# A change to a kernel

A Trainium2 kernel in raw Bass. Each change is traced through the code before it is run; then its result is given, and at the end why.

## The inputs

From the reference program:

~~~python
D_MODEL = 1024
BATCH = 1
SEQ = 1024
DEPTH = 1
DEC_BATCH = 1
DEC_SEQ = 32
PAST_LEN = 1024
CHUNK = 64
N_HEADS = 16
N_KV_HEADS = 4
HEAD_DIM = 64
GROUP = N_HEADS // N_KV_HEADS
WINDOW = 128
N_BACK_CHUNKS = WINDOW // CHUNK
D_ATTN = N_HEADS * HEAD_DIM
D_KV = N_KV_HEADS * HEAD_DIM
D_LRU = D_MODEL
N_LRU_BLOCKS = 16
LRU_BLOCK = D_LRU // N_LRU_BLOCKS
LRU_C = 8.0
LRU_CONV_W = 4
D_FF = 3 * D_MODEL
FFN_CONV_W = 3
N_BRANCH = 2
D_IN = 2 * D_LRU + D_ATTN + 2 * D_KV + N_BRANCH * D_MODEL
IN_SPLITS = [D_LRU, 2 * D_LRU, 2 * D_LRU + D_ATTN, 2 * D_LRU + D_ATTN + D_KV, 2 * D_LRU + D_ATTN + 2 * D_KV]
EPS = 1e-6
NEG = -1e30
kernel_name = "hawk_swa_sink_convffn_stream"
~~~

The reference program's inputs, by name, type and shape:

~~~text
x_prompt: float32 [1, 1024, 1024]
x_sample: float32 [1, 32, 1024]
state_lru_conv: float32 [1, 1, 3, 1024]
state_lru_h: float32 [1, 1, 1024]
cache_k: float32 [1, 1, 128, 4, 64]
cache_v: float32 [1, 1, 128, 4, 64]
state_ffn_conv: float32 [1, 1, 2, 3072]
g_mix: float32 [1, 1024]
w_in: float32 [1, 1024, 5632]
b_gate: float32 [1, 2048]
w_lru_conv: float32 [1, 4, 1024]
b_lru_conv: float32 [1, 1024]
w_lru_a: float32 [1, 16, 64, 64]
b_lru_a: float32 [1, 1024]
w_lru_i: float32 [1, 16, 64, 64]
b_lru_i: float32 [1, 1024]
lru_lambda: float32 [1, 1024]
g_q: float32 [1, 64]
g_k: float32 [1, 64]
attn_sink: float32 [1, 16]
w_br_lru: float32 [1, 1024, 1024]
w_br_attn: float32 [1, 1024, 1024]
w_out: float32 [1, 1024, 1024]
g_ffn: float32 [1, 1024]
w_up: float32 [1, 1024, 6144]
w_ffn_conv: float32 [1, 3, 3072]
b_ffn_conv: float32 [1, 3072]
w_down: float32 [1, 3072, 1024]
~~~

## The kernel

This version passes the check below. Parts that the changes do not touch are left out, as marked.

~~~python
from contextlib import ExitStack
import concourse.bass as bass
import numpy as np
from concourse import mybir
F32 = mybir.dt.float32
F32R = mybir.dt.float32r
ACT = mybir.ActivationFunctionType
ALU = mybir.AluOpType
AXX = mybir.AxisListType.X
P = 128
DM, SEQ, DSEQ, PAD = 1024, 1024, 32, 4
NH, NKV, HD, CHUNK, WIN = 16, 4, 64, 64, 128
DFF = 3 * DM
KT = DM // P
FT = DFF // P
SMP = SEQ + PAD
T = SMP + DSEQ
CHUNKS = [(0, 354), (354, 354), (708, 352)]
# ... lines 19 to 21 left out
ATT_PAIRS = 3
PAIR_G1 = 2 * ATT_PAIRS
PAIR_R = PAIR_G1 + KT
PAIR_G0 = PAIR_R + KT
PAIR_O = PAIR_G0 + KT
PAIR_F = PAIR_O + KT // 2
FFN_PARTS = FT // KT
PAIRS_PER_PART = KT + KT // 2
# ... lines 30 to 42 stand in the diff
X_END = X_DVE["F"] + FFN_PARTS * DOWN
Y_END = Y_DVE["F"] + FFN_PARTS * (UP + DOWN)
VEC = {}
_at = 0
for _name, _n in (("bg_lru", KT), ("bg_att", KT), ("conv_w", 4 * KT), ("conv_b", KT), ("b_a", KT), ("b_i", KT), ("lam", KT),
# ... lines 48 to 52 left out
class Count:
    def __init__(self, sem):
        self.sem, self.n, self.turns = sem, 0, []
    def inc(self, ins):
        ins.then_inc(self.sem, 1)
# ... lines 58 to 69 left out
def build(nc, xT, W, wab, vecs, mats, kc, vc, yT, o_lconv, o_h, o_fconv, o_kp, o_ks, o_vp, o_vs):
    ctx = ExitStack()
    with ctx:
        def sem(name):
            return ctx.enter_context(nc.semaphore(name))
# ... lines 75 to 83 left out
        def sb(name, shape, dt=F32, at=None):
            return place(name, shape, dt, at)[0]
        FULL = [P, KT, T]
        x_hi, _ = place("x_hi", FULL, F32R)
        x_lo, _ = place("x_lo", FULL, F32R)
        c_hi, at_c = place("c_hi", FULL, F32R)
        d_lo, at_d = place("d_lo", FULL, F32R)
        act_lo, at_e = place("act_lo", FULL, F32R)
        resid = sb("resid", FULL, F32, at_c)
        sqsum = sb("sqsum", FULL, F32, at_d)
        merged = sb("merged", FULL, F32, at_e)
# ... lines 95 to 104 left out
        for s in range(2):
# ... lines 106 to 108 left out
            w_hi.append(sb(f"w_hi{s}", [P, DM], F32R))
        vec = sb("vec", [P, NVEC])
        mat = sb("mat", [P, 3, P])
        ident, ones, bones = mat[:, 0, :], mat[:, 1, :], mat[:, 2, :]
        halfb = sb("halfb", [P, 4 * KT])
        lamc = sb("lamc", [P, 2, KT])
        lam_t = sb("lam_t", [P, 5, KT])
        st_lconv = sb("st_lconv", [P, KT, 2, LRU_HIST])
        st_h = sb("st_h", [P, KT, 2])
        st_fconv = sb("st_fconv", [P, FT, 2, FFN_HIST])
        negsink = sb("negsink", [P, 12])
# ... lines 120 to 125 stand in the diff
        U = sb("U", [P, LRU_HIST + T], F32, tr)
        base[0] += gates_bytes
        FA = sb("FA", [P, T])
        FI = sb("FI", [P, T])
        FS = sb("FS", [P, T])
        XC = [sb(f"XC{i}", [P, 354]) for i in range(3)]
        wabs = sb("wabs", [P, 2, P])
        at = [tr]
        def ta(name, shape):
            size = 4 * int(np.prod(shape[1:]))
            t = sb(name, shape, F32, at[0])
# ... lines 137 to 149 left out
        GV = [ta(f"GV{i}", [P, 354]) for i in range(3)]
        at = [tr]
        nacc = ta("nacc", [P, T])
# ... lines 153 to 155 left out
        ntmp = [ta(f"ntmp{i}", [P, 354]) for i in range(4)]
        bankpair = [ctx.enter_context(nc.psum_tensor(f"banks{b}", [P, 2, 512], F32)) for b in range(4)]
        bank = [bankpair[b // 2][:, b % 2, :] for b in range(8)]
        XB, YB = bank[0:3], bank[3:6]
# ... lines 160 to 165 left out
        def row(t, k, c0, cn):
            if isinstance(k, int):
                return t[:, k, c0:c0 + cn]
            return t[:, bass.ds(k, 1), c0:c0 + cn].rearrange("p a n -> p (a n)")
        def cols(c0, n):
            return slice(c0, c0 + n) if isinstance(c0, int) else bass.ds(c0, n)
        s_vec = sem("tables_loaded")
        s_x = [sem(f"x_loaded{k}") for k in range(KT)]
        s_cache = sem("cache_loaded")
        s_xres = [sem(f"residual_x_loaded{k}") for k in range(2)]
        s_wab = sem("lru_gate_weights_loaded")
        wx_loaded, wy_loaded = sem("wx_loaded"), sem("wy_loaded")
        wx_ready, wy_ready = sem("wx_ready"), sem("wy_ready")
        w_hi_done = sem("w_hi_done")
        x_done, y_done = sem("x_done"), sem("y_done")
        x_act, y_act = sem("x_freed_by_act"), sem("y_freed_by_act")
        x_dve, y_dve = sem("x_freed_by_dve"), sem("y_freed_by_dve")
        act_c, dve_c = sem("act_chain"), sem("dve_chain")
# ... lines 184 to 189 stand in the diff
            sem(f"att_{x}") for x in ("staged", "scores", "stats", "exp", "normalised", "transposed", "p_copied",
                                      "v_copied", "out", "hi", "lo"))
        r_u, r_fix, r_x0, r_xc, r_ps, r_tanh, r_sqa, r_om, r_root, r_h, r_gelu, r_z, r_hi, r_lo = (
            sem(f"lru_{x}") for x in ("u", "history", "x0", "xc", "psum", "tanh", "a_squared", "one_minus_a2", "root", "h",
                                      "gelu", "z", "hi", "lo"))
        m_mrg, m_hi, m_lo = sem("merged"), sem("merged_hi"), sem("merged_lo")
        f_fix, f_c0, f_conv, f_gelu, f_hi, f_lo = (
            sem(f"ffn_{x}") for x in ("history", "c0", "conv", "gelu", "hi", "lo"))
        s_out = sem("outputs_stored")
        s_own = [sem(f"own_{x}") for x in ("pool", "pe", "act")]
        block = ctx.enter_context(nc.Block())
        NB = NC + 1
        STG = 3 * NC + 5
        GEN = NC - 4
        @block.sync
        def _(sp):
            for k in range(KT):
                sp.dma_start(resid[:, k, :], xT[k]).then_inc(s_x[k], 16)
# ... lines 208 to 212 left out
            sp.wait_ge(n_acc, KT)
            sp.dma_start(kcs[:, :, :], kc).then_inc(s_cache, 16)
            sp.dma_start(vcs[:, :, :], vc).then_inc(s_cache, 16)
            with sp.Fori(0, NPAIR - 1) as i:
                for s, (done, loaded) in enumerate(((x_done, wx_loaded), (y_done, wy_loaded))):
                    sp.wait_ge(done, i * 3 + 3)
                    sp.dma_start(w_raw[s][:, :], W[bass.ds(i * 2 + (2 + s), 1)].rearrange("a p n -> (a p) n")).then_inc(loaded, 16)
            sp.wait_ge(r_lo, START + 3 * KT)
# ... lines 221 to 224 left out
            for k in range(KT):
                sp.wait_ge(x_dve if k % 2 == 0 else y_dve, (X_END if k % 2 == 0 else Y_END) - 3 * (KT // 2 - 1 - k // 2))
                sp.dma_start(yT[k], resid[:, k, :]).then_inc(s_out, 16)
            sp.wait_ge(s_out, 16 * (8 + 3 + KT))
        @block.gpsimd
        def _(pool):
            def split(p):
                for s, (loaded, ready) in enumerate(((wx_loaded, wx_ready), (wy_loaded, wy_ready))):
                    pool.wait_ge(loaded, p * 16 + 16)
                    if not isinstance(p, int):
                        pool.sem_inc(s_own[0], 1)
# ... lines 236 to 241 stand in the diff
                nc.gpsimd.tensor_copy(qs[s][:, :, :], qT[:, :, cols(q0, CHUNK)]).then_inc(a_stg, 1)
                nc.gpsimd.tensor_copy(ks[s][:, 0:keys], kG[:, cols(k0, keys)]).then_inc(a_stg, 1)
                if b is not None:
                    pool.wait_ge(a_T, b - 1)
# ... lines 246 to 252 stand in the diff
                pool.wait_ge(y_act, 3 * (p0 + ATT_PAIRS))
                if a:
                    pool.wait_ge(a_O, B0)
                stage(None, 0, 0, 0, CHUNK)
                stage(None, 1, CHUNK, 0, 2 * CHUNK)
                with pool.Fori(0, (NC - 2) // 2) as i:
                    for s in range(2):
                        stage(i * 2 + (B0 + 2 + s), s, i * (2 * CHUNK) + (2 + s) * CHUNK, i * (2 * CHUNK) + s * CHUNK, 3 * CHUNK)
                pool.wait_ge(a_T, B0 + NC - 1)
                pool.wait_ge(s_cache, 32)
                nc.gpsimd.tensor_copy(qs[0][:, 0:2, :].rearrange("p a b -> p (a b)").rearrange("p (a b) -> p a b", b=DSEQ),
                                      qT[:, :, SMP:T]).then_inc(a_stg, 1)
                nc.gpsimd.tensor_scalar(ks[0][:, 0:WIN], kcs[:, a, :], V("g_q"), 0.0, ALU.mult, ALU.add).then_inc(a_stg, 1)
# ... lines 266 to 273 stand in the diff
                cc, cn = CHUNKS[n]
                for k in range(KT):
                    if before is not None:
                        before(k)
                    for j, (w, x) in enumerate(((w_hi, hi), (w_hi, lo), (w_lo, hi))):
                        last = nc.tensor.matmul(bank[3 * s + n][:, 0:cn], w[s][:, k * P:(k + 1) * P], x[:, k, cc:cc + cn],
                                                start=(k == 0 and j == 0), stop=(k == KT - 1 and j == 2))
                last.then_inc(x_done if s == 0 else y_done, 1)
            def tile(s, i, p0, hi, lo, free=None, freed=None, before=None, after=None):
                pe.wait_ge(wx_ready if s == 0 else wy_ready, i + (p0 + 1))
                for n, (c0, cn) in enumerate(CHUNKS):
                    if free is not None:
                        pe.wait_ge(free, freed + (n - 2))
                    chunk(s, n, hi, lo, None if before is None else lambda k: before(n, k))
                    if after is not None:
                        after(n)
            def loop_tiles(p0, trips, hix, lox, hiy, loy, fx, x0, fy, y0):
                with pe.Fori(0, trips) as i:
                    tile(0, i, p0, hix, lox, fx, i * 3 + x0)
                    tile(1, i, p0, hiy, loy, fy, i * 3 + y0)
            def last_row(sem_, value):
                def before(n, k):
                    if k == KT - 1:
                        pe.wait_ge(sem_, value + (n + 1))
# ... lines 298 to 308 stand in the diff
                last.then_inc(n_ps, 1)
                for b, (n, off) in enumerate(NORM_BLOCKS):
                    if b % 3 == 0:
                        pe.wait_ge(n_dg, 3 * which + n + 1)
                    last = nc.tensor.matmul(bank[5 + n][:, off:off + P], ones, dg[:, b, :], start=True, stop=True)
# ... lines 314 to 317 left out
            for a in range(2):
                p0, B0, G0 = ATT_PAIRS * a, NB * a, STG * a
# ... lines 320 to 323 left out
                pe.wait_ge(x_act, 3 * (p0 + 1))
# ... lines 325 to 351 left out
                def transposes(b, s, keys, units, staged):
                    groups = groups_of(keys)
# ... lines 354 to 363 left out
                def product(b, keys, units):
                    groups = groups_of(keys)
# ... lines 366 to 385 left out
                transposes(B0 + NC - 2, 0, 3 * CHUNK, 2, G0 + 3 * NC - 3)
                pe.wait_ge(a_stg, G0 + STG - 2)
# ... lines 388 to 390 left out
                last.then_inc(a_S, 1)
                product(B0 + NC - 2, 3 * CHUNK, 2)
                transposes(B0 + NC - 1, 1, 3 * CHUNK, 2, G0 + 3 * NC)
                product(B0 + NC - 1, 3 * CHUNK, 2)
# ... lines 395 to 410 stand in the diff
                lru_gates(j, 0)
# ... lines 412 to 425 stand in the diff
            with pe.Fori(0, FFN_PARTS) as f:
                pe.wait_ge(x_dve, f * DOWN + X_DVE["F"])
                pe.sem_inc(s_own[1], 1)
                with pe.Fori(0, KT) as j:
                    pair = f * PAIRS_PER_PART + j
                    tile(0, pair, PAIR_F, x_hi, x_lo, x_act, f * UP + j * 3 + X_ACT["F"], before=normed(1))
                    tile(1, pair, PAIR_F, x_hi, x_lo, y_dve, f * (UP + DOWN) + j * 3 + Y_DVE["F"])
                pe.wait_ge(f_lo, f * (3 * KT) + 3 * (KT - 1))
                pe.wait_ge(x_act, f * UP + (X_ACT["F"] + UP))
                pe.sem_inc(s_own[1], 1)
                with pe.Fori(0, KT // 2) as j:
                    pair = f * PAIRS_PER_PART + j
                    tile(0, pair, PAIR_F + KT, act_hi, act_lo, x_dve, f * DOWN + j * 3 + X_DVE["F"],
                         before=last_row(f_lo, f * (3 * KT) + 3 * (KT - 1)))
                    tile(1, pair, PAIR_F + KT, act_hi, act_lo, y_dve, f * (UP + DOWN) + j * 3 + (Y_DVE["F"] + UP))
        @block.scalar
        def _(act):
            A = nc.scalar.activation
            def wait(sem_, value):
# ... lines 445 to 450 stand in the diff
                    with act.Fori(0, 2) as i:
                        for h in range(4):
                            wait(n_f32, i * 4 + (KT * (3 * which + n) + h + 1))
                            A(row(x_hi, i * 4 + h, c0, cn), ntmp[h][:, 0:cn], ACT.Copy).then_inc(n_hi, 1)
            act.sem_inc(r_tanh, START)
            for k in range(KT):
                act.wait_ge(s_x[k], 16)
                A(merged[:, k, :], resid[:, k, :], ACT.Square).then_inc(n_sq, 1)
            act.wait_ge(s_eps, 1)
            norm(0)
# ... lines 461 to 463 left out
            A(lam_t[:, 0, :], V("lam", 0, KT), ACT.Abs).then_inc(act_c, 1)
            act.wait_ge(act_c, 1)
            A(lam_t[:, 1, :], lam_t[:, 0, :], ACT.Exp, scale=-1.0).then_inc(s_exp_lam, 1)
            for a in range(2):
                p0, B0 = ATT_PAIRS * a, NB * a
                if a:
                    act.wait_ge(s_out, 16 * 4)
                for n, (c0, cn) in enumerate(CHUNKS):
                    act.wait_ge(x_done, 3 * p0 + n + 1)
                    A(kN[:, c0:c0 + cn], bank[n][:, 0:cn], ACT.Copy)
                    A(kG[:, c0:c0 + cn], bank[n][:, 0:cn], ACT.Square).then_inc(x_act, 1)
                for n, (c0, cn) in enumerate(CHUNKS):
                    act.wait_ge(y_done, 3 * p0 + n + 1)
                    A(vT[:, c0:c0 + cn], bank[3 + n][:, 0:cn], ACT.Copy).then_inc(y_act, 1)
                for n, (c0, cn) in enumerate(CHUNKS):
                    act.wait_ge(k_ps, 3 * a + n + 1)
                    A(nrs[:, c0:c0 + cn], bank[6 + n % 2][:, 0:cn], ACT.Sqrt, bias=epsc[:, 0:1], scale=1.0 / HD).then_inc(k_rt, 1)
                with act.Fori(0, ATT_PAIRS - 1) as i:
                    for s, (done, free) in enumerate(((x_done, x_act), (y_done, y_act))):
                        for n, (c0, cn) in enumerate(CHUNKS):
                            wait(done, i * 3 + (3 * p0 + 3 + n + 1))
                            A(row(qT, i * 2 + s, c0, cn), bank[3 * s + n][:, 0:cn], ACT.Copy).then_inc(free, 1)
                        wait(free, i * 3 + (3 * p0 + 6))
                        A(q2[:, 0:NC, bass.ds(i * (2 * CHUNK) + s * CHUNK, CHUNK)],
                          row(qT, i * 2 + s, 0, SEQ).rearrange("p (c n) -> p c n", n=CHUNK), ACT.Square)
                        A(q2[:, NC, bass.ds(i * (2 * DSEQ) + s * DSEQ, DSEQ)], row(qT, i * 2 + s, SMP, DSEQ), ACT.Square).then_inc(q_sq, 1)
                act.wait_ge(q_ps, a + 1)
                A(rq[:, :], bank[7][:, 0:4 * NC + 2], ACT.Sqrt, bias=epsc[:, 1:2]).then_inc(q_rt, 1)
                act.wait_ge(k_rdy, a + 1)
                act.wait_ge(y_act, 3 * (p0 + 1))
                act.dma_start(o_kp[a], kN[:, SEQ - WIN:SEQ]).then_inc(s_out, 16)
                act.dma_start(o_ks[a], kN[:, SMP:T]).then_inc(s_out, 16)
                act.dma_start(o_vp[a], vT[:, SEQ - WIN:SEQ]).then_inc(s_out, 16)
                act.dma_start(o_vs[a], vT[:, SMP:T]).then_inc(s_out, 16)
                def exps(b, s, keys, nu):
# ... lines 499 to 501 left out
                    for v in range(nu):
                        b_, c_ = (2 * s + v // 2, v % 2 * 192) if nu == 4 else (v, 0)
                        last = A(pr[s][:, v, 0:keys], bank[b_][:, c_:c_ + keys], ACT.Exp,
                                 bias=sm[:, 2, v:v + 1], scale=sm[:, 1, v:v + 1], accum_out=sm[:, 5, v:v + 1])
                    last.then_inc(a_exp, 1)
                def evac(b, keys, nu):
# ... lines 508 to 510 left out
                    A(pt[0][0:kn, 0:nu * P], bank[4][0:kn, 0:nu * P], ACT.Copy).then_inc(a_ev, 1)
                def hi(b, c0, cn):
                    wait(a_O, b + 1)
# ... lines 514 to 521 left out
                with act.Fori(0, GEN // 2) as i:
# ... lines 523 to 525 left out
                        exps(i * 2 + (B0 + 4 + s), s, 3 * CHUNK, 4)
                evac(B0 + NC - 2, 3 * CHUNK, 4)
                hi(B0 + NC - 2, SEQ - 2 * CHUNK, CHUNK)
                exps(B0 + NC, 0, WIN + DSEQ, 2)
                evac(B0 + NC - 1, 3 * CHUNK, 4)
# ... lines 531 to 543 stand in the diff
            def lru_u(j):
                for n, (c0, cn) in enumerate(CHUNKS):
                    wait(x_done, j * 3 + (3 * PAIR_R + n + 1))
                    A(U[:, LRU_HIST + c0:LRU_HIST + c0 + cn], bank[n][:, 0:cn], ACT.Copy).then_inc(x_act, 1)
            def lru_x0(j):
                wait(r_fix, j + 1)
                for n, (c0, cn) in enumerate(CHUNKS):
                    A(XC[n][:, 0:cn], U[:, LRU_HIST + c0:LRU_HIST + c0 + cn], ACT.Identity,
                      bias=VD("conv_b", j), scale=VD("conv_w", j * 4 + 3)).then_inc(r_x0, 1)
            def lru_decay(j):
                for n, (c0, cn) in enumerate(CHUNKS):
                    ck = slice(c0, c0 + cn)
                    wait(r_ps, j * 3 + (n + 1))
                    A(FA[:, ck], bank[6][:, 0:cn], ACT.Tanh, bias=halfb[:, cols(j + 2 * KT, 1)], scale=0.5)
                    A(FI[:, ck], bank[7][:, 0:cn], ACT.Tanh, bias=halfb[:, cols(j + 3 * KT, 1)], scale=0.5).then_inc(r_tanh, 1)
                    wait(r_tanh, j * 3 + (START + n + 1))
                    A(row(resid, j, c0, cn), FA[:, ck], ACT.Tanh, bias=lamc[:, 0, cols(j, 1)], scale=lamc[:, 0, cols(j, 1)])
                    A(FA[:, ck], FA[:, ck], ACT.Exp, bias=lamc[:, 1, cols(j, 1)], scale=lamc[:, 1, cols(j, 1)]).then_inc(act_c, 1)
                    wait(act_c, j * 3 + (n + 2))
                    A(FS[:, ck], FA[:, ck], ACT.Square).then_inc(r_sqa, 1)
            def lru_root(j):
                act.wait_ge(r_om, j * 3 + 3)
                A(FS[:, :], FS[:, :], ACT.Sqrt, scale=0.25).then_inc(r_root, 1)
            def lru_gelu(j):
                for n, (c0, cn) in enumerate(CHUNKS):
                    wait(y_done, j * 3 + (3 * PAIR_R + n + 1))
                    A(row(sqsum, j, c0, cn), bank[3 + n][:, 0:cn], ACT.Gelu_apprx_tanh).then_inc(y_act, 1)
            def lru_hi(j):
                for n, (c0, cn) in enumerate(CHUNKS):
                    wait(r_z, j * 3 + (n + 1))
                    A(row(c_hi, j, c0, cn), FA[:, c0:c0 + cn], ACT.Copy).then_inc(r_hi, 1)
            load_wab(0)
            act.wait_ge(y_dve, Y_DVE["G0"])
# ... lines 577 to 580 left out
            with act.Fori(0, KT - 1) as j:
                wait(r_xc, j * 3 + 3)
                lru_u(j + 1)
                wait(r_lo, j * 3 + START)
                lru_decay(j)
                load_wab(j + 1)
                lru_root(j)
                lru_x0(j + 1)
                lru_gelu(j + 1)
                lru_hi(j)
            act.wait_ge(r_lo, START + 3 * (KT - 1))
# ... lines 592 to 598 stand in the diff
            for n, (c0, cn) in enumerate(CHUNKS):
                act.wait_ge(m_mrg, 3 * (KT - 1) + n + 1)
                A(row(x_hi, KT - 1, c0, cn), row(merged, KT - 1, c0, cn), ACT.Copy, scale=0.5).then_inc(m_hi, 1)
            act.wait_ge(y_done, 3 * PAIR_O)
            for h in range(2):
                kk = slice(h * KT // 2, (h + 1) * KT // 2)
                act.dma_start(sqsum[:, kk, :], xT[kk].rearrange("k p n -> p k n")).then_inc(s_xres[h], 16)
# ... lines 606 to 613 stand in the diff
                    p3 = f * (3 * PAIRS_PER_PART) + j * 3
                    used = f * (UP + DOWN) + j * 3 + Y_DVE["F"]
                    ft = f * KT + j
                    for n, (c0, cn) in enumerate(CHUNKS):
                        act.wait_ge(x_done, p3 + (3 * PAIR_F + n + 1))
                        A(GB[:, FFN_HIST + c0:FFN_HIST + c0 + cn], bank[n][:, 0:cn], ACT.Copy).then_inc(x_act, 1)
                    wait(f_fix, ft + 1)
                    for n, (c0, cn) in enumerate(CHUNKS):
                        wait(y_dve, used + (n - 2))
                        A(GC[n][:, 0:cn], GB[:, FFN_HIST + c0:FFN_HIST + c0 + cn], ACT.Identity,
                          bias=VD("fconv_b", ft), scale=VD("fconv_w", ft * 3 + 2)).then_inc(f_c0, 1)
                    for n, (c0, cn) in enumerate(CHUNKS):
                        wait(f_conv, ft * 3 + (n + 1))
                        A(GC[n][:, 0:cn], GC[n][:, 0:cn], ACT.Gelu_apprx_tanh).then_inc(f_gelu, 1)
                    for n, (c0, cn) in enumerate(CHUNKS):
                        wait(y_dve, used + (n + 1))
                        A(row(act_hi, j, c0, cn), GV[n][:, 0:cn], ACT.Copy).then_inc(f_hi, 1)
        @block.vector
        def _(dve):
# ... lines 633 to 637 left out
            def norm(which):
                g = "g_ffn" if which else "g_mix"
                root, y, m, t = (nst[:, i, :] for i in range(4))
                dve.wait_ge(n_rt, which + 1)
                link(D.reciprocal(y, root))
                D.tensor_scalar(m, bank[7][:, 0:2 * len(NORM_BLOCKS)], -0.5 / DM, -0.5 * EPS, ALU.mult, ALU.add)
                link(D.tensor_tensor(t, y, y, ALU.mult))
                link(D.tensor_tensor(t, t, m, ALU.mult))
                link(D.scalar_tensor_tensor(y, t, 1.5, y, ALU.add, ALU.mult))
                for b, (n, off) in enumerate(NORM_BLOCKS):
                    last = D.tensor_scalar(dg[:, b, :], ident, y[:, 2 * b:2 * b + 1], None, ALU.mult)
                    if b % 3 == 2:
                        last.then_inc(n_dg, 1)
# ... lines 651 to 670 stand in the diff
            dve.sem_inc(r_lo, START)
            D.memset(epsc[:, 0:1], EPS)
            D.memset(epsc[:, 1:2], HD * EPS).then_inc(s_eps, 1)
            link(D.memset(nacc[:, :], 0.0))
            for k in range(KT):
                dve.wait_ge(n_sq, k + 1)
                if k:
                    dve.wait_ge(n_acc, k)
                D.tensor_tensor(nacc[:, :], nacc[:, :], merged[:, k, :], ALU.add).then_inc(n_acc, 1)
            norm(0)
# ... lines 681 to 694 left out
            D.tensor_scalar(lamc[:, 1, :], ac, -4.0, None, ALU.mult).then_inc(s_lamc, 1)
            link(D.tensor_scalar(negsink[:, :], V("sink_p", 0, 12), -1.0, None, ALU.mult))
            for a in range(2):
                p0, B0 = ATT_PAIRS * a, NB * a
# ... lines 699 to 710 left out
                def stats(b, s, keys, nu, r0, sink0):
# ... lines 712 to 723 left out
                    D.tensor_tensor(sm[:, 3, 0:nu], sm[:, 2, 0:nu], negsink[:, sink0:sink0 + nu], ALU.subtract).then_inc(a_stat, 1)
# ... lines 725 to 740 left out
                def lo(b, c0, cn):
                    dve.wait_ge(a_hi, b + 1)
                    D.tensor_tensor(d_lo[:, 4 * a:4 * a + 4, cols(c0, cn)], bank[7][:, 0:4 * cn].rearrange("p (a b) -> p a b", b=cn),
                                    c_hi[:, 4 * a:4 * a + 4, cols(c0, cn)].bitcast(F32), ALU.subtract).then_inc(a_lo, 1)
# ... lines 745 to 752 left out
                with dve.Fori(0, GEN // 2) as i:
                    ch.enter(i, 2 * 5)
                    for s in range(2):
# ... lines 756 to 758 left out
                        lo(i * 2 + (B0 + 2 + s), i * (2 * CHUNK) + (2 + s) * CHUNK, CHUNK)
# ... lines 760 to 762 left out
                stats(B0 + NC, 0, WIN + DSEQ, 2, 4 * NC, 8 + 2 * a)
                lo(B0 + NC - 2, SEQ - 2 * CHUNK, CHUNK)
                evac(B0 + NC - 1, 3 * CHUNK, 4)
                normalise(B0 + NC, 0, WIN + DSEQ, 2)
                lo(B0 + NC - 1, SEQ - CHUNK, CHUNK)
# ... lines 768 to 779 stand in the diff
                dve.wait_ge(x_act, j * 3 + (X_ACT["R"] + 3))
                for r, c0 in enumerate((SEQ, T)):
                    D.tensor_copy(st_lconv[:, cols(j, 1), r, :].rearrange("p a n -> p (a n)"), U[:, c0:c0 + LRU_HIST])
                D.tensor_copy(U[:, SMP:SMP + LRU_HIST], VD("conv0", j * LRU_HIST, LRU_HIST)).then_inc(r_fix, 1)
            def lru_conv(j, n):
                c0, cn = CHUNKS[n]
                dve.wait_ge(r_x0, j * 3 + (n + 1))
                for tap in (2, 1, 0):
                    ins = D.scalar_tensor_tensor(XC[n][:, 0:cn], U[:, tap + c0:tap + c0 + cn], VD("conv_w", j * 4 + tap),
                                                 XC[n][:, 0:cn], ALU.mult, ALU.add)
# ... lines 790 to 792 left out
            def lru_inputs(j):
                for n, (c0, cn) in enumerate(CHUNKS):
                    ck = slice(c0, c0 + cn)
                    dve.wait_ge(r_tanh, j * 3 + (START + n + 1))
                    D.scalar_tensor_tensor(FI[:, ck], FI[:, ck], 1.0, XC[n][:, 0:cn], ALU.add, ALU.mult)
                    dve.wait_ge(r_sqa, j * 3 + (n + 1))
                    D.scalar_tensor_tensor(FS[:, ck], FS[:, ck], 1.0, row(resid, j, c0, cn), ALU.add, ALU.mult).then_inc(r_om, 1)
            def lru_scan(j):
# ... lines 801 to 804 left out
                D.tensor_tensor_scan(FI[:, SMP:T], FA[:, SMP:T], FI[:, SMP:T], VD("h0", j), ALU.mult, ALU.add).then_inc(r_h, 1)
# ... lines 806 to 808 left out
                for n, (c0, cn) in enumerate(CHUNKS):
                    dve.wait_ge(y_act, j * 3 + (Y_ACT["R"] + n + 1))
                    D.tensor_tensor(FA[:, c0:c0 + cn], FI[:, c0:c0 + cn], row(sqsum, j, c0, cn), ALU.mult).then_inc(r_z, 1)
            def lru_lo(j):
                for n, (c0, cn) in enumerate(CHUNKS):
                    dve.wait_ge(r_hi, j * 3 + (n + 1))
                    D.tensor_tensor(row(d_lo, j, c0, cn), FA[:, c0:c0 + cn], row(c_hi, j, c0, cn).bitcast(F32),
                                    ALU.subtract).then_inc(r_lo, 1)
# ... lines 817 to 819 left out
            with dve.Fori(0, KT - 1) as j:
# ... lines 821 to 824 left out
                lru_conv(j + 1, 0)
                lru_lo(j)
                lru_conv(j + 1, 1)
                lru_conv(j + 1, 2)
                ch.leave(KT - 1)
# ... lines 830 to 850 stand in the diff
                                       row(x_hi, KT - 1, c0, cn).bitcast(F32), ALU.mult, ALU.subtract).then_inc(m_lo, 1)
            for h in range(2):
                dve.wait_ge(s_xres[h], 16)
            link(D.memset(nacc[:, :], 0.0))
            with dve.Fori(0, KT // 2) as i:
                for s, (done, free) in enumerate(((x_done, x_dve), (y_done, y_dve))):
                    for n, (c0, cn) in enumerate(CHUNKS):
# ... lines 858 to 866 stand in the diff
                ch.enter(f, 3 * KT)
                with dve.Fori(0, KT) as j:
                    ch.enter(j, 3)
                    p3 = f * (3 * PAIRS_PER_PART) + j * 3
                    ft = f * KT + j
                    dve.wait_ge(x_act, f * UP + j * 3 + (X_ACT["F"] + 3))
                    for r, c0 in enumerate((SEQ, T)):
                        D.tensor_copy(st_fconv[:, bass.ds(ft, 1), r, :].rearrange("p a n -> p (a n)"), GB[:, c0:c0 + FFN_HIST])
                    D.tensor_copy(GB[:, SMP:SMP + FFN_HIST], VD("fconv0", ft * FFN_HIST, FFN_HIST)).then_inc(f_fix, 1)
                    for n, (c0, cn) in enumerate(CHUNKS):
# ... lines 877 to 883 left out
                    for n, (c0, cn) in enumerate(CHUNKS):
                        dve.wait_ge(f_gelu, ft * 3 + (n + 1))
                        dve.wait_ge(y_done, p3 + (3 * PAIR_F + n + 1))
                        D.tensor_tensor(GV[n][:, 0:cn], GC[n][:, 0:cn], bank[3 + n][:, 0:cn], ALU.mult).then_inc(y_dve, 1)
                    for n, (c0, cn) in enumerate(CHUNKS):
                        dve.wait_ge(f_hi, ft * 3 + (n + 1))
                        D.tensor_tensor(row(act_lo, j, c0, cn), GV[n][:, 0:cn], row(act_hi, j, c0, cn).bitcast(F32),
                                        ALU.subtract).then_inc(f_lo, 1)
                    ch.leave(KT)
                ch.leave(FFN_PARTS)
                with dve.Fori(0, KT // 2) as i:
                    for s, (done, free) in enumerate(((x_done, x_dve), (y_done, y_dve))):
                        for n, (c0, cn) in enumerate(CHUNKS):
                            dve.wait_ge(done, f * (3 * PAIRS_PER_PART) + i * 3 + (3 * (PAIR_F + KT) + n + 1))
                            D.tensor_tensor(row(resid, i * 2 + s, c0, cn), row(resid, i * 2 + s, c0, cn), bank[3 * s + n][:, 0:cn],
                                            ALU.add).then_inc(free, 1)
# ... lines 900 to 904 left out
def kernel(**inputs):
# ... lines 906 to 913 left out
    u, y, q, k, v, g0, g1 = np.split(w_in, np.cumsum([DM, DM, DM, NKV * HD, NKV * HD, DM]), axis=1)
    q = _tiles(q[:, rows])
    k, v, u, y, g0, g1 = (_tiles(w) for w in (k, v, u, y, g0, g1))
    br_l, br_a = _tiles(x["w_br_lru"][0]), _tiles(x["w_br_attn"][0][rows])
    out = _tiles(x["w_out"][0])
    gate, up = (_tiles(w) for w in np.split(x["w_up"][0], 2, axis=1))
    down = [_tiles(w) for w in np.split(x["w_down"][0], FFN_PARTS, axis=0)]
# ... lines 921 to 929 stand in the diff
            slots += [gate[KT * f + j], up[KT * f + j]]
        slots += list(down[f])
    W = np.stack(slots)
    assert W.shape[0] == NSLOT
    xT = np.zeros((DM, T), f32)
    xT[:, :SEQ], xT[:, SMP:] = x["x_prompt"][0].T, x["x_sample"][0].T
# ... lines 936 to 957 left out
    two = np.kron(np.eye(2, dtype=f32), np.ones((HD, HD), f32))
# ... lines 959 to 982 left out
~~~

## The check

Each version is built for the chip and then run in the instruction-level simulator with its race detector on. The run must end, and the outputs must be finite and agree with the reference within bounds. A version can fail by a data race, a semaphore race, a deadlock, NaN or inf, wrong values, a read of memory that it has not written, or a refusal by the build. The simulator fills memory that was never written with NaN and refuses most reads of bytes that still belong to an earlier tile. The race detector takes semaphore waits and drains, with what follows from them, as order. Queue order serves between TensorE's matmuls and transposes, except in the row-tile case below; on another engine it does not order a compute instruction's write after an earlier compute instruction's read, whatever the distance. It also counts as data races, when nothing orders them, two engines on one PSUM bank and 32-partition quadrant, reads included; two matmuls from different row tiles of one tiling mode into one bank and quadrant; and two Pool instructions in which different Q7 cores both read or both write the same 16 partitions, the cores being counted from each operand's start partition. A wait on an engine's compute instruction covers its earlier compute instructions. Most reads of SBUF or PSUM bytes last written under another tensor's name are refused, padding included.

## Change 1, to the kernel above

~~~diff
--- before.py
+++ after.py
@@ -30,13 +30,14 @@
 NPAIR = PAIR_F + FFN_PARTS * PAIRS_PER_PART
 NSLOT = 2 * NPAIR
 X_ACT = dict(G1=6 * ATT_PAIRS)
-X_ACT["R"] = X_ACT["G1"] + 3 * KT
+X_ACT["R"] = X_ACT["G1"] + 3
 X_ACT["G0"] = X_ACT["R"] + 3 * KT
-X_ACT["F"] = X_ACT["G0"] + 3 * KT
-Y_ACT = dict(R=6 * ATT_PAIRS)
-Y_ACT["O"] = Y_ACT["R"] + 3 * KT
-X_DVE = dict(O=3, F=3 + 3 * KT // 2)
-Y_DVE = dict(G1=3, G0=3 + 3 * KT, O=3 + 6 * KT, F=3 + 6 * KT + 3 * KT // 2)
+X_ACT["F"] = X_ACT["G0"] + 3
+Y_ACT = dict(G1=6 * ATT_PAIRS)
+Y_ACT["R"] = Y_ACT["G1"] + 3 * (KT - 1)
+Y_ACT["G0"] = Y_ACT["R"] + 3 * KT
+X_DVE = dict(G1=3, G0=3 * KT, O=6 * KT - 3, F=6 * KT - 3 + 3 * KT // 2)
+Y_DVE = dict(G1=3, G0=6, O=9, F=9 + 3 * KT // 2)
 START = 4
 NORM_BLOCKS = [(n, min(P * b, cn - P)) for n, (_, cn) in enumerate(CHUNKS) for b in range(3)]
 UP, DOWN = 3 * KT, 3 * KT // 2
@@ -120,6 +121,7 @@
         rq = sb("rq", [P, 4 * NC + 2])
         nrq = sb("nrq", [P, 4 * NC + 2])
         epsc = sb("epsc", [P, 2])
+        warm = sb("warm", [P, 1])
         tr = base[0]
         gates_bytes = 3 * 1440
         GG = [sb(f"GG{i}", [P, 354], F32, tr + 1440 * i) for i in range(3)]
@@ -184,6 +186,7 @@
         s_eps, s_exp_lam, s_lamc = sem("eps_set"), sem("exp_lambda"), sem("lambda_ready")
         n_sq, n_acc, n_ps, n_rt, n_dg, n_bc, n_f32, n_hi, n_lo = (
             sem(f"norm_{x}") for x in ("squares", "summed", "psum", "root", "diagonals", "broadcast", "f32", "hi", "lo"))
+        n_lop = sem("norm_lo_by_pool")
         k_ps, k_rt, k_rdy = (sem(f"knorm_{x}") for x in ("psum", "root", "ready"))
         q_sq, q_ps, q_rt = sem("q_squares"), sem("q_sums"), sem("q_root")
         a_stg, a_S, a_stat, a_exp, a_nrm, a_T, a_ev, a_evv, a_O, a_hi, a_lo = (
@@ -236,6 +239,14 @@
                     nc.gpsimd.tensor_scalar(w_hi[s][:, :], w_raw[s][:, :], 1.0, 0.0, ALU.mult, ALU.add).then_inc(w_hi_done, 1)
                     pool.wait_ge(w_hi_done, p * 2 + (s + 1))
                     nc.gpsimd.tensor_tensor(w_lo[s][:, :], w_raw[s][:, :], w_hi[s][:, :].bitcast(F32), ALU.subtract).then_inc(ready, 1)
+            def norm(which):
+                for n, (c0, cn) in enumerate(CHUNKS):
+                    with pool.Fori(0, 2) as i:
+                        for h in range(3):
+                            pool.wait_ge(n_hi, i * 4 + (KT * (3 * which + n) + h + 1))
+                            pool.sem_inc(s_own[0], 1)
+                            nc.gpsimd.tensor_tensor(row(x_lo, i * 4 + h, c0, cn), ntmp[h][:, 0:cn],
+                                                    row(x_hi, i * 4 + h, c0, cn).bitcast(F32), ALU.subtract).then_inc(n_lop, 1)
             def stage(b, s, q0, k0, keys):
                 if b is not None:
                     pool.wait_ge(a_S, b - 1)
@@ -246,7 +257,10 @@
                 nc.gpsimd.tensor_copy(vs[s][:, 0:keys], vT[:, cols(k0, keys)]).then_inc(a_stg, 1)
             for a in range(2):
                 B0, p0 = NB * a, ATT_PAIRS * a
-                for p in range(p0 + a, p0 + ATT_PAIRS + 1):
+                if a == 0:
+                    split(0)
+                    norm(0)
+                for p in range(p0 + 1, p0 + ATT_PAIRS + 1):
                     split(p)
                 pool.wait_ge(k_rdy, a + 1)
                 pool.wait_ge(x_act, 3 * (p0 + ATT_PAIRS))
@@ -266,8 +280,11 @@
                 nc.gpsimd.tensor_copy(ks[0][:, WIN:WIN + DSEQ], kG[:, SMP:T]).then_inc(a_stg, 1)
                 nc.gpsimd.tensor_copy(vs[0][:, 0:WIN], vcs[:, a, :]).then_inc(a_stg, 1)
                 nc.gpsimd.tensor_copy(vs[0][:, WIN:WIN + DSEQ], vT[:, SMP:T]).then_inc(a_stg, 1)
-            with pool.Fori(0, NPAIR - 2 * ATT_PAIRS - 1) as i:
+            with pool.Fori(0, PAIR_F - 2 * ATT_PAIRS) as i:
                 split(i + (2 * ATT_PAIRS + 1))
+            norm(1)
+            with pool.Fori(0, NPAIR - PAIR_F - 1) as i:
+                split(i + (PAIR_F + 1))
         @block.tensor
         def _(pe):
             def chunk(s, n, hi, lo, before=None):
@@ -298,11 +315,13 @@
                 return before
             def normed(which):
                 def before(n, k):
-                    if k % (KT // 2) == 0:
-                        pe.wait_ge(n_lo, START + KT * (3 * which + n) + k + KT // 2)
+                    if k % 4 == 0:
+                        groups = 2 * (3 * which + n) + k // 4 + 1
+                        pe.wait_ge(n_lo, START + groups)
+                        pe.wait_ge(n_lop, START + 3 * groups)
                 return before
             def norm_sums(which):
-                pe.wait_ge(n_acc, KT * (which + 1))
+                pe.wait_ge(n_acc, KT * (3 * which + 1))
                 for b, (n, off) in enumerate(NORM_BLOCKS):
                     c0 = CHUNKS[n][0] + off
                     last = nc.tensor.matmul(bank[7][:, 2 * b:2 * b + 2], nacc[:, c0:c0 + P], ones[:, 0:2], start=True, stop=True)
@@ -395,16 +414,29 @@
                 transposes(B0 + NC, 0, WIN + DSEQ, 1, G0 + STG)
                 product(B0 + NC, WIN + DSEQ, 1)
             pe.wait_ge(a_lo, 2 * NB)
-            loop_tiles(PAIR_G1, KT, x_hi, x_lo, c_hi, d_lo, x_act, X_ACT["G1"], y_dve, Y_DVE["G1"])
-            pe.wait_ge(y_dve, Y_DVE["G0"])
+            def gated(p0, stage, after=None, before=None):
+                xa, ya, xd = X_ACT[stage], Y_ACT[stage], X_DVE[stage]
+                tile(0, 0, p0, x_hi, x_lo, x_act, xa, after=after)
+                tile(1, 0, p0, x_hi, x_lo, y_act, ya)
+                pe.wait_ge(x_act, xa + 3)
+                if before is not None:
+                    pe.wait_ge(r_lo, START + 3 * (KT - 1))
+                tile(0, 0, p0 + 1, c_hi, d_lo, before=before)
+                tile(1, 0, p0 + 1, x_hi, x_lo, y_act, ya + 3)
+                with pe.Fori(0, KT - 3) as i:
+                    tile(0, i, p0 + 2, c_hi, d_lo, x_dve, i * 3 + (xd + 3))
+                    tile(1, i, p0 + 2, x_hi, x_lo, y_act, i * 3 + (ya + 6))
+                tile(0, 0, p0 + KT - 1, c_hi, d_lo, x_dve, xd + 3 * (KT - 2))
+                tile(1, 0, p0 + KT - 1, c_hi, d_lo, y_act, ya + 3 * (KT - 1))
+            gated(PAIR_G1, "G1")
             def lru_gates(j, n):
                 cn = CHUNKS[n][1]
                 pe.wait_ge(r_xc, j * 3 + (n + 1))
                 pe.wait_ge(r_tanh, j * 3 + (START + n))
                 nc.tensor.matmul(bank[6][:, 0:cn], wabs[:, 0, :], XC[n][:, 0:cn], start=True, stop=True)
                 nc.tensor.matmul(bank[7][:, 0:cn], wabs[:, 1, :], XC[n][:, 0:cn], start=True, stop=True).then_inc(r_ps, 1)
-            tile(0, 0, PAIR_R, x_hi, x_lo, x_act, X_ACT["R"])
-            tile(1, 0, PAIR_R, x_hi, x_lo)
+            tile(0, 0, PAIR_R, x_hi, x_lo, x_dve, X_DVE["G0"])
+            tile(1, 0, PAIR_R, x_hi, x_lo, y_dve, Y_DVE["G0"])
             with pe.Fori(0, KT - 1) as j:
                 tile(0, j, PAIR_R + 1, x_hi, x_lo, x_act, j * 3 + (X_ACT["R"] + 3))
                 pe.wait_ge(s_wab, j * 16 + 16)
@@ -412,14 +444,9 @@
                 tile(1, j, PAIR_R + 1, x_hi, x_lo, y_act, j * 3 + (Y_ACT["R"] + 3), after=lambda n: n < 2 and lru_gates(j, n + 1))
             pe.wait_ge(s_wab, 16 * KT)
             lru_gates(KT - 1, 0)
-            tile(0, 0, PAIR_G0, x_hi, x_lo, x_act, X_ACT["G0"], after=lambda n: n < 2 and lru_gates(KT - 1, n + 1))
-            pe.wait_ge(y_act, Y_ACT["O"])
-            pe.wait_ge(r_lo, START + 3 * (KT - 1))
-            tile(1, 0, PAIR_G0, c_hi, d_lo, before=last_row(r_lo, START + 3 * (KT - 1)))
-            loop_tiles(PAIR_G0 + 1, KT - 1, x_hi, x_lo, c_hi, d_lo, x_act, X_ACT["G0"] + 3, y_dve, Y_DVE["G0"] + 3)
-            pe.wait_ge(x_act, X_ACT["F"])
+            gated(PAIR_G0, "G0", after=lambda n: n < 2 and lru_gates(KT - 1, n + 1), before=last_row(r_lo, START + 3 * (KT - 1)))
             pe.wait_ge(m_lo, KT - 1)
-            tile(0, 0, PAIR_O, x_hi, x_lo, before=last_row(m_lo, KT - 1))
+            tile(0, 0, PAIR_O, x_hi, x_lo, x_dve, X_DVE["O"], before=last_row(m_lo, KT - 1))
             tile(1, 0, PAIR_O, x_hi, x_lo, y_dve, Y_DVE["O"])
             loop_tiles(PAIR_O + 1, KT // 2 - 1, x_hi, x_lo, x_hi, x_lo, x_dve, X_DVE["O"] + 3, y_dve, Y_DVE["O"] + 3)
             norm_sums(1)
@@ -445,6 +472,7 @@
                 act.wait_ge(sem_, value)
                 act.sem_inc(s_own[2], 1)
             def norm(which):
+                A(warm[:, :], epsc[:, 0:1], ACT.Sqrt)
                 act.wait_ge(n_ps, which + 1)
                 A(nst[:, 0, :], bank[7][:, 0:2 * len(NORM_BLOCKS)], ACT.Sqrt, bias=epsc[:, 0:1], scale=1.0 / DM).then_inc(n_rt, 1)
                 for n, (c0, cn) in enumerate(CHUNKS):
@@ -531,13 +559,17 @@
                 hi(B0 + NC - 1, SEQ - CHUNK, CHUNK)
                 evac(B0 + NC, WIN + DSEQ, 2)
                 hi(B0 + NC, SMP, DSEQ)
-            def gates(p0, half0, used):
-                with act.Fori(0, KT) as j:
+            def gates(p0, half0, stage):
+                for n, (c0, cn) in enumerate(CHUNKS):
+                    act.wait_ge(x_done, 3 * p0 + n + 1)
+                    A(GG[n][:, 0:cn], bank[n][:, 0:cn], ACT.Tanh, bias=halfb[:, half0:half0 + 1], scale=0.5).then_inc(x_act, 1)
+                with act.Fori(0, KT - 1) as i:
                     for n, (c0, cn) in enumerate(CHUNKS):
-                        wait(x_done, j * 3 + (3 * p0 + n + 1))
-                        wait(y_dve, j * 3 + (used + n - 2))
-                        A(GG[n][:, 0:cn], bank[n][:, 0:cn], ACT.Tanh, bias=halfb[:, bass.ds(j + half0, 1)], scale=0.5).then_inc(x_act, 1)
-            gates(PAIR_G1, KT, Y_DVE["G1"])
+                        wait(y_done, i * 3 + (3 * p0 + n + 1))
+                        wait(x_dve, i * 3 + (X_DVE[stage] + n + 1))
+                        A(GG[n][:, 0:cn], bank[3 + n][:, 0:cn], ACT.Tanh, bias=halfb[:, bass.ds(i + (half0 + 1), 1)],
+                          scale=0.5).then_inc(y_act, 1)
+            gates(PAIR_G1, KT, "G1")
             def load_wab(j):
                 src = wab[j] if isinstance(j, int) else wab[bass.ds(j, 1)].rearrange("a p m n -> (a p) m n")
                 act.dma_start(wabs[:, :, :], src).then_inc(s_wab, 16)
@@ -592,7 +624,7 @@
             lru_decay(KT - 1)
             lru_root(KT - 1)
             lru_hi(KT - 1)
-            gates(PAIR_G0, 0, Y_DVE["G0"])
+            gates(PAIR_G0, 0, "G0")
             with act.Fori(0, KT - 1) as k:
                 wait(m_mrg, k * 3 + 3)
                 A(row(x_hi, k, 0, T), row(merged, k, 0, T), ACT.Copy, scale=0.5).then_inc(m_hi, 1)
@@ -606,8 +638,9 @@
             act.wait_ge(m_lo, KT + 2)
             with act.Fori(0, KT // 2) as i:
                 for s, (free, freed) in enumerate(((x_dve, X_DVE), (y_dve, Y_DVE))):
-                    wait(free, i * 3 + (freed["O"] + 3))
-                    A(row(merged, i * 2 + s, 0, T), row(resid, i * 2 + s, 0, T), ACT.Square).then_inc(n_sq, 1)
+                    for n, (c0, cn) in enumerate(CHUNKS):
+                        wait(free, i * 3 + (freed["O"] + n + 1))
+                        A(row(merged, i * 2 + s, c0, cn), row(resid, i * 2 + s, c0, cn), ACT.Square).then_inc(n_sq, 1)
             norm(1)
             with act.Fori(0, FFN_PARTS) as f:
                 with act.Fori(0, KT) as j:
@@ -651,20 +684,17 @@
                 for n, (c0, cn) in enumerate(CHUNKS):
                     dve.wait_ge(n_bc, 3 * which + n + 1)
                     with dve.Fori(0, 2) as i:
-                        first = KT * (3 * which + n)
-                        def f32(h):
-                            dve.wait_ge(n_lo, i * 4 + (START + first + h - 3))
+                        groups = 2 * (3 * which + n)
+                        for h in range(4):
+                            if h < 3:
+                                dve.wait_ge(n_lop, i * 3 + (START + 3 * groups + h - 2))
+                            else:
+                                dve.wait_ge(n_lo, i + (START + groups))
                             D.scalar_tensor_tensor(ntmp[h][:, 0:cn], row(resid, i * 4 + h, c0, cn), VD(g, i * 4 + h),
                                                    bank[5 + n][:, 0:cn], ALU.mult, ALU.mult).then_inc(n_f32, 1)
-                        def lo(h):
-                            dve.wait_ge(n_hi, i * 4 + (first + h + 1))
-                            D.tensor_tensor(row(x_lo, i * 4 + h, c0, cn), ntmp[h][:, 0:cn],
-                                            row(x_hi, i * 4 + h, c0, cn).bitcast(F32), ALU.subtract).then_inc(n_lo, 1)
-                        f32(0)
-                        for h in range(1, 4):
-                            f32(h)
-                            lo(h - 1)
-                        lo(3)
+                        dve.wait_ge(n_hi, i * 4 + (4 * groups + 4))
+                        D.tensor_tensor(row(x_lo, i * 4 + 3, c0, cn), ntmp[3][:, 0:cn],
+                                        row(x_hi, i * 4 + 3, c0, cn).bitcast(F32), ALU.subtract).then_inc(n_lo, 1)
             dve.sem_inc(x_dve, 3)
             dve.sem_inc(y_dve, 3)
             dve.sem_inc(n_lo, START)
@@ -768,12 +798,25 @@
                 evac(B0 + NC, WIN + DSEQ, 2)
                 lo(B0 + NC, SMP, DSEQ)
             dve.wait_ge(s_out, 16 * 8)
-            with dve.Fori(0, KT) as j:
-                for n, (c0, cn) in enumerate(CHUNKS):
-                    dve.wait_ge(x_act, j * 3 + (X_ACT["G1"] + n + 1))
-                    dve.wait_ge(y_done, j * 3 + (3 * PAIR_G1 + n + 1))
-                    D.scalar_tensor_tensor(row(merged, j, c0, cn), GG[n][:, 0:cn], 1.0, bank[3 + n][:, 0:cn],
-                                           ALU.add, ALU.mult).then_inc(y_dve, 1)
+            def joins(p0, stage, join):
+                ya = Y_ACT[stage]
+                dve.wait_ge(x_act, X_ACT[stage] + 3)
+                with dve.Fori(0, KT - 1) as j:
+                    for n in range(3):
+                        dve.wait_ge(y_act, j * 3 + (ya + n - 2))
+                        dve.wait_ge(x_done, j * 3 + (3 * p0 + 3 + n + 1))
+                        join(j, n, XB, x_dve)
+            def last_join(p0, stage, join):
+                for n in range(3):
+                    dve.wait_ge(y_act, Y_ACT[stage] + 3 * (KT - 2) + n + 1)
+                    dve.wait_ge(y_done, 3 * (p0 + KT - 1) + n + 1)
+                    join(KT - 1, n, YB, y_dve)
+            def join_attention(j, n, banks, freed):
+                c0, cn = CHUNKS[n]
+                D.scalar_tensor_tensor(row(merged, j, c0, cn), GG[n][:, 0:cn], 1.0, banks[n][:, 0:cn],
+                                       ALU.add, ALU.mult).then_inc(freed, 1)
+            joins(PAIR_G1, "G1", join_attention)
+            last_join(PAIR_G1, "G1", join_attention)
             dve.wait_ge(y_dve, Y_DVE["G0"])
             link(D.memset(U[:, 0:LRU_HIST], 0.0))
             def lru_history(j):
@@ -830,21 +873,17 @@
             lru_inputs(KT - 1)
             lru_scan(KT - 1)
             lru_lo(KT - 1)
-            def join(j):
-                for n, (c0, cn) in enumerate(CHUNKS):
-                    dve.wait_ge(x_act, j * 3 + (X_ACT["G0"] + n + 1))
-                    dve.wait_ge(y_done, j * 3 + (3 * PAIR_G0 + n + 1))
-                    D.scalar_tensor_tensor(GV[n][:, 0:cn], GG[n][:, 0:cn], 1.0, bank[3 + n][:, 0:cn],
-                                           ALU.add, ALU.mult).then_inc(y_dve, 1)
-                    dve.wait_ge(y_dve, j * 3 + (Y_DVE["G0"] + n + 1))
-                    D.tensor_tensor(row(merged, j, c0, cn), row(merged, j, c0, cn), GV[n][:, 0:cn], ALU.add).then_inc(m_mrg, 1)
-            with dve.Fori(0, KT - 1) as j:
-                join(j)
+            def join_lru(j, n, banks, freed):
+                c0, cn = CHUNKS[n]
+                D.scalar_tensor_tensor(GV[n][:, 0:cn], GG[n][:, 0:cn], 1.0, banks[n][:, 0:cn], ALU.add, ALU.mult).then_inc(freed, 1)
+                dve.wait_ge(freed, Y_DVE["G0"] + n + 1 if freed is y_dve else j * 3 + (X_DVE["G0"] + n + 1))
+                D.tensor_tensor(row(merged, j, c0, cn), row(merged, j, c0, cn), GV[n][:, 0:cn], ALU.add).then_inc(m_mrg, 1)
+            joins(PAIR_G0, "G0", join_lru)
             with dve.Fori(0, KT - 1) as k:
                 dve.wait_ge(m_hi, k + 1)
                 D.scalar_tensor_tensor(row(x_lo, k, 0, T), row(merged, k, 0, T), 0.5, row(x_hi, k, 0, T).bitcast(F32),
                                        ALU.mult, ALU.subtract).then_inc(m_lo, 1)
-            join(KT - 1)
+            last_join(PAIR_G0, "G0", join_lru)
             for n, (c0, cn) in enumerate(CHUNKS):
                 dve.wait_ge(m_hi, KT + n)
                 D.scalar_tensor_tensor(row(x_lo, KT - 1, c0, cn), row(merged, KT - 1, c0, cn), 0.5,
@@ -858,9 +897,9 @@
                         dve.wait_ge(done, i * 3 + (3 * PAIR_O + n + 1))
                         D.tensor_tensor(row(resid, i * 2 + s, c0, cn), bank[3 * s + n][:, 0:cn], row(sqsum, i * 2 + s, c0, cn),
                                         ALU.add).then_inc(free, 1)
-                    dve.wait_ge(n_sq, i * 2 + (KT + s + 1))
-                    dve.wait_ge(n_acc, i * 2 + (KT + s))
-                    D.tensor_tensor(nacc[:, :], nacc[:, :], row(merged, i * 2 + s, 0, T), ALU.add).then_inc(n_acc, 1)
+                        dve.wait_ge(n_sq, i * 6 + (KT + 3 * s + n + 1))
+                        dve.wait_ge(n_acc, i * 6 + (KT + 3 * s + n - 2))
+                        D.tensor_tensor(nacc[:, c0:c0 + cn], nacc[:, c0:c0 + cn], row(merged, i * 2 + s, c0, cn), ALU.add).then_inc(n_acc, 1)
             norm(1)
             link(D.memset(GB[:, 0:FFN_HIST], 0.0))
             with dve.Fori(0, FFN_PARTS) as f:
@@ -921,9 +960,12 @@
     slots = []
     for a in range(2):
         slots += [k[a], v[a], *q[4 * a:4 * a + 4]]
-    for one, two in ((g1, br_a), (u, y), (g0, br_l)):
-        for j in range(KT):
-            slots += [one[j], two[j]]
+    def gated(g, b):
+        return [g[0], g[1]] + [w for j in range(KT - 2) for w in (b[j], g[j + 2])] + [b[KT - 2], b[KT - 1]]
+    slots += gated(g1, br_a)
+    for j in range(KT):
+        slots += [u[j], y[j]]
+    slots += gated(g0, br_l)
     slots += list(out)
     for f in range(FFN_PARTS):
         for j in range(KT):
~~~

### Trace

1. The hunks, in order.
- Constants: `X_ACT`, `Y_ACT`, `X_DVE`, `Y_DVE` get new bases. With KT=8 these are X_ACT G1=18, R=21, G0=45, F=48; Y_ACT G1=18, R=39, G0=63; X_DVE G1=3, G0=24, O=45, F=57; Y_DVE G1=3, G0=6, O=9, F=21.
- `warm`, a new `[P, 1]` SBUF tensor.
- `n_lop`, a new semaphore.
- Pool: new `norm(which)` writing `x_lo` rows from `ntmp[0..2]`; it is called after `split(0)` and between the two split loops.
- PE: `normed` waits on `n_lo` and `n_lop`; `norm_sums` waits on a larger `n_acc`.
- PE: `gated` replaces `loop_tiles` for G1 and G0, and the R and O first tiles take new waits.
- ACT: a `warm` Sqrt, a rewritten `gates`, and Square per chunk.
- DVE: `norm` does only row h=3 of `x_lo`; `joins` and `last_join` replace the join loops; `nacc` is summed per chunk.
- Host: weight slots are reordered by `gated(g, b)`.

2. Constants against increments. `x_dve` starts with `dve.sem_inc(x_dve, 3)`, gains 7*3 in `joins` G1 (24), 21 in G0 (45) and 12 in O (57). `y_dve` goes 3, 6, 9, 21. `x_act` goes 18, 21, 45, 48. `y_act` goes 18, 39, 63. Every base agrees.

3. Do weight slots match tiles? The list is g0,g1 / b0,g2 / ... / b5,g7 / b6,b7, which is 8 pairs. PE does pair p0 as x,x; pair p0+1 as c,x; the loop i=0..4 does pairs p0+2..p0+6; the last pair is c,c. Gate tiles use `x_hi` and branch tiles use `c_hi`, so the order fits.

4. Are PSUM banks freed before reuse? In G1, loop trip i=0 waits `x_dve` at 6+n-2, so 4+n, which join 0 chunk n supplies (3+n+1). Trip 4 waits 16+n, which join 4 supplies. The last x tile waits 21+n-2, from join 5. The y tile of trip 0 waits `y_act` 24+n-2, so 22+n, from gates trip 1. The last y tile waits 37+n, from gates trip 6. R begins on `x_dve` 22+n and `y_dve` 4+n, the seventh and the last join. All closed.

5. GG reuse. `gates` trip i overwrites `GG[n]` after `wait(x_dve, i*3 + (X_DVE[stage] + n + 1))`, so 4+n at i=0: join 0 has read it. Join j=1 waits `y_act` 18+3+n-2, so 19+n: gate 1 is written. The last join waits 18+18+n+1. Closed. The first three gate writes have lost a `y_dve` wait, but its thresholds 1..3 in G1 were met by the initial `sem_inc`; what orders them there is `x_done`, whose tile follows `pe.wait_ge(a_lo, 2 * NB)`.

6. Does G0 block itself? PE issues tile 0 with the remaining `lru_gates` behind its chunks, then tile 1 on x operands, then `pe.wait_ge(x_act, 48)`. ACT reaches `gates` after `lru_hi(KT - 1)`, which needs only those `lru_gates`. The `c_hi` rows are covered by `r_lo` 25 and `last_row`. No cycle arises here.

7. Pool operands. `ntmp`, `x_lo` and `x_hi` are SBUF, so the PSUM ban stated in the Trainium skill (PSUM page) for GpSimd does not bite. All three operands start on the same partitions, so each Q7 core stays on its own 16. The only new SBUF tensor is one 4-byte column, `warm`. `warm` reads `epsc`, which is ordered by `act.wait_ge(s_eps, 1)`.

8. The `n_lop` handshake in norm(0), by hand. DVE at n=0, i=0 has groups=0. For h=0 it executes `dve.wait_ge(n_lop, i * 3 + (START + 3 * groups + h - 2))`, which is 0 + (4+0+0-2) = 2. Then it writes `ntmp[0]` and increments `n_f32`. Who has raised `n_lop` to 2 by then?
- The only instruction printed that increments it is Pool's `.then_inc(n_lop, 1)`.
- Pool's first such instruction sits behind `pool.wait_ge(n_hi, ... + h + 1)` = 1.
- `n_hi` rises from ACT's `A(row(x_hi, ...), ntmp[h]...)`, behind `wait(n_f32, 1)`.
- `n_f32` rises from the DVE instruction that stands after the wait for 2.

9. Is there a starting credit of START on `n_lop`? The older scheme has `dve.sem_inc(n_lo, START)`, and the others are `sem_inc(r_lo, START)` and `act.sem_inc(r_tanh, START)`. The hunk around the initial increments prints `x_dve`, `y_dve` and `n_lo`; the next line of the listing is `dve.sem_inc(r_lo, START)`. Nothing there raises `n_lop`. Could a left-out line? `n_lop` is introduced by this diff, so an unchanged line cannot name it, and every changed line is printed. The credit is missing, so the value is 0 when DVE asks for 2.

10. Does everything before that point run, so the wait is really reached? `norm(0)` on DVE needs `n_rt`, `n_dg` and `n_bc`: ACT's squares, DVE's `nacc` with `n_acc` reaching 8, and PE's `norm_sums(0)` waiting `KT * (3 * 0 + 1)` = 8. These proceed. Pool's `split(0)` needs only two loaded weight tiles. So DVE arrives at the wait, with Pool held at `n_hi` 1, ACT at `n_f32` 1 and PE at the `n_lo`/`n_lop` waits of its first tile or earlier. PE's own threshold START+3 = 7 would also depend on the same credit.

11. The O hunk, briefly. Square chunk n waits its residual add. DVE's `n_sq` wait at i=0,s=0 is 8+n+1 and the chain wait on `n_acc` is 8+n-2, which advances by one per chunk; `norm_sums(1)` waits 8*4 = 32, and 8+24 are made. Sound.

12. Weighing. The gate pipeline, slots and bank counts hold up. The `n_lop` counting assumes an offset of START at its consumers, while its producer count starts from zero. This closes a cycle DVE -> ACT -> Pool -> DVE at the first row of the first normalisation, on every schedule, with no earlier fault found. The forecast is a run that never ends.

Verdict before the run: it deadlocks (chance of passing: 3 in 100).

### Result

The version deadlocked.

~~~text
DeadlockException: Deadlock detected!
simulate(): machine quiescent with 5 timeline(s) still parked — deadlock:
  Core 0: DVE waits for PL, PL waits for ACT, ACT waits for DVE.
  The program has branches, so an instruction said to be still to come may never run.
  Core 0: DVE is stuck at I-8007 (FusedRegOps, just before kernel.py:693): norm_lo_by_pool (Sem138) is 0 and must be >= 2. PL I-214 (TensorTensor, kernel.py:248) would add 1, but comes 2 instructions after I-213, where PL is stuck; 17 more instructions would add to it.
  Core 0: PL is stuck at I-213 (EventSemaphore, just before kernel.py:248): norm_hi (Sem136) is 0 and must be >= 1. ACT I-4344 (Activation, kernel.py:482) would add 1, but comes 2 instructions after I-4337, where ACT is stuck; 23 more instructions would add to it.
  Core 0: ACT is stuck at I-4337 (EventSemaphore, just before kernel.py:482): norm_f32 (Sem135) is 0 and must be >= 1. DVE I-5896 (TensorScalarPtr, kernel.py:693) would add 1, but comes 2 instructions after I-8007, where DVE is stuck; 23 more instructions would add to it.
  Core 0: PE is stuck at I-803 (EventSemaphore, just before kernel.py:296): norm_lo (Sem137) is 4 and must be >= 5. DVE I-5968 (TensorTensor, kernel.py:696) would add 1, but comes 17 instructions after I-8007, where DVE is stuck; 5 more instructions would add to it.
  Core 0: SP is stuck at I-7851 (FusedRegOps, just before kernel.py:222): x_done (Sem118) is 0 and must be >= 3. PE I-829 (Matmult, kernel.py:296) would add 1, but comes 25 instructions after I-803, where PE is stuck; 53 more instructions would add to it.
~~~

## Trying a fix

Steps 8 and 9 of the trace found this fault. `norm_lo_by_pool` (`n_lop`) is 0 where DVE asks for 2, so `norm_f32` and `norm_hi` stay at 0 for ACT and Pool. The credit of `START`, 4, belongs beside the one for `n_lo`, because every consumer of `n_lop` already counts from it.

~~~diff
--- before.py
+++ after.py
@@ -699,4 +699,5 @@
             dve.sem_inc(y_dve, 3)
             dve.sem_inc(n_lo, START)
+            dve.sem_inc(n_lop, START)
             dve.sem_inc(r_lo, START)
             D.memset(epsc[:, 0:1], EPS)
~~~

With a credit of 4 the first waits for 2, 3 and 4 pass. Pool's six rows per chunk then give PE its 7 and 10, and DVE waits for Pool's last read before it reuses a slot. The second normalisation starts from 22, as its waits expect. The risk is a fault hidden behind the first hang, mainly an overlap of `ntmp` with tensors whose placement is left out; the printed bank and gate counts close. Chance of passing: 84 in 100.

The patched version passed the check.

The pass confirms that the credit of `START` opens the ring and that the counts on `n_lop` hold through both normalisations in the simulator; the patched version was not run on a chip. The feared overlap of `ntmp` with tensors placed in left-out lines did not show. The patch cures the fault and adds no wait. Pool keeps its share of `x_lo`, and no part of the change is given up.

## Why change 1 failed

The rule comes from the code's own counts: a semaphore whose waits are offset by a starting credit needs that credit before the first of them. Before the change DVE wrote all four rows of a group's `x_lo` itself and counted them on `n_lo`, which `dve.sem_inc(n_lo, START)` had raised, so its first threshold of 1 was met at once. A chip would hang too: by the code no increment can arrive (not run).

The trace in hindsight. Steps 8, 9 and 10 decided it and hold: the first `n_lop` threshold, the missing starting credit, and the fact that DVE reaches that wait. Step 10's "PE at the `n_lo`/`n_lop` waits of its first tile" matches PE at `norm_lo` 4 of 5, that is START + 1 with groups = 1; its `n_lop` threshold of 7 stands behind that. Step 10 is loose in listing `n_dg` among what DVE needs: DVE raises `n_dg` and PE waits on it, on the way to `n_bc`. Its conclusion stands. It also rests on left-out lines, among them the one that raises `n_bc`, and the stop at I-8007, just before kernel.py:693 and past DVE's `n_bc` wait, bears it out. The deadlock settles nothing about steps 4 to 6 and 11; the pass of the patched version, which changes nothing there, supports their closings in the simulator.

To carry over. When a change moves part of a handshake to a new semaphore and keeps thresholds offset by a starting credit such as START, find the line that gives the new semaphore that credit and compute the first trip's threshold from zero.
